# Reordering the S5 phase: impulse-response blocks computed after the state-input loop, the skip term added on TensorE, and the second C-times-power table built in slices

A Trainium2 kernel in raw Bass, reviewed for correctness before it was run.

## The reference

~~~python
import math
import jax, jax.numpy as jnp
from jax import lax
import numpy as np
D_MODEL = 1024
BATCH = 1
SEQ = 1024
DEPTH = 2
N_META = 16
N_A_LAYERS = DEPTH // 2
N_B_LAYERS = DEPTH - N_A_LAYERS
SSM_GROUP = 16
SSM_GROUPS = D_MODEL // SSM_GROUP
SSM_STATE = 64
DT_MIN = 1e-3
DT_MAX = 1e-1
HEAD_DIM = 64
N_Q_HEADS = D_MODEL // HEAD_DIM
N_KV_HEADS = 4
GQA_GROUP = N_Q_HEADS // N_KV_HEADS
KV_DIM = N_KV_HEADS * HEAD_DIM
WINDOW = 128
BLOCK = 128
PAD_FRONT = BLOCK - N_META
NEG = -1e30
N_EXPERT_GROUPS = 4
EXPERTS_PER_GROUP = 8
N_EXPERTS = N_EXPERT_GROUPS * EXPERTS_PER_GROUP
TOP_K = 2
D_EXPERT = D_MODEL // 2
MOE_BLOCK = 128
RMS_EPS = 1e-6
kernel_name = 'yoco_s5_swa_sink_hier_moe'
F32 = jnp.float32
def rmsnorm(x, g):
    xf = x.astype(F32)
    y = xf * lax.rsqrt(jnp.mean(xf * xf, axis=-1, keepdims=True) + RMS_EPS)
    return (y * g.astype(F32)).astype(x.dtype)
def s5_mixer(u, a_re, a_im, log_dt, b_re, b_im, c_re, c_im, d_skip, w_glu):
    bsz, L, _ = u.shape
    uf = u.astype(F32)
    ug = uf.reshape(bsz, L, SSM_GROUPS, SSM_GROUP).astype(jnp.complex64)
    lam = lax.complex(a_re.astype(F32), a_im.astype(F32))
    dt = jnp.exp(log_dt.astype(F32))[:, None]
    a_bar = jnp.exp(lam * dt)
    b = lax.complex(b_re.astype(F32), b_im.astype(F32))
    b_bar = ((a_bar - 1.0) / lam)[:, :, None] * b
    bu = jnp.einsum('blgc,gpc->blgp', ug, b_bar)
    a_seq = jnp.broadcast_to(a_bar, bu.shape)
    def combine(e1, e2):
        a1, s1 = e1
        a2, s2 = e2
        return a2 * a1, a2 * s1 + s2
    _, states = lax.associative_scan(combine, (a_seq, bu), axis=1)
    c = lax.complex(c_re.astype(F32), c_im.astype(F32))
    y = jnp.einsum('blgp,gcp->blgc', states, c).real.reshape(bsz, L, D_MODEL)
    z = jax.nn.gelu(y + d_skip.astype(F32) * uf).astype(u.dtype)
    val, gate = jnp.split(z @ w_glu, 2, axis=-1)
    return val * jax.nn.sigmoid(gate)
def to_blocks(t):
    t = jnp.pad(t, ((0, 0), (PAD_FRONT, 0)) + ((0, 0),) * (t.ndim - 2))
    return t.reshape((t.shape[0], t.shape[1] // BLOCK, BLOCK) + t.shape[2:])
def band_keys(tb):
    prev = jnp.pad(tb, ((0, 0), (1, 0), (0, 0), (0, 0), (0, 0)))[:, :-1]
    return jnp.concatenate([prev, tb], axis=2)
def shared_kv(h, w_kv, b_kv):
    bsz, L, _ = h.shape
    k, v = jnp.split(h @ w_kv + b_kv, 2, axis=-1)
    k = k.reshape(bsz, L, N_KV_HEADS, HEAD_DIM)
    v = v.reshape(bsz, L, N_KV_HEADS, HEAD_DIM)
    k_band = band_keys(to_blocks(k))
    v_band = band_keys(to_blocks(v))
    return k_band, v_band, k[:, :N_META], v[:, :N_META]
def swa_sink_attention(h, w_q, b_q, sinks, w_o, b_o, k_band, v_band, k_meta, v_meta):
    bsz, L, _ = h.shape
    q = (h @ w_q + b_q).reshape(bsz, L, N_KV_HEADS, GQA_GROUP, HEAD_DIM)
    qb = to_blocks(q)
    nb = qb.shape[1]
    scale = HEAD_DIM ** -0.5
    s_band = jnp.einsum('bnqkgd,bnskd->bnkgqs', qb, k_band).astype(F32) * scale
    s_meta = jnp.einsum('bnqkgd,bmkd->bnkgqm', qb, k_meta).astype(F32) * scale
    qpos = jnp.arange(nb)[:, None] * BLOCK + jnp.arange(BLOCK)[None, :]
    kpos = jnp.arange(nb)[:, None] * BLOCK - BLOCK + jnp.arange(2 * BLOCK)[None, :]
    diff = qpos[:, :, None] - kpos[:, None, :]
    band_ok = (kpos[:, None, :] >= BLOCK) & (diff >= 0) & (diff < WINDOW)
    mpos = PAD_FRONT + jnp.arange(N_META)
    meta_ok = mpos[None, None, :] <= qpos[:, :, None]
    s_band = jnp.where(band_ok[None, :, None, None], s_band, NEG)
    s_meta = jnp.where(meta_ok[None, :, None, None], s_meta, NEG)
    sink = sinks.astype(F32).reshape(1, 1, N_KV_HEADS, GQA_GROUP, 1, 1)
    sink = jnp.broadcast_to(sink, s_meta.shape[:-1] + (1,))
    probs = jax.nn.softmax(jnp.concatenate([sink, s_meta, s_band], axis=-1), axis=-1)
    p_meta = probs[..., 1:1 + N_META].astype(v_band.dtype)
    p_band = probs[..., 1 + N_META:].astype(v_band.dtype)
    o = (jnp.einsum('bnkgqm,bmkd->bnqkgd', p_meta, v_meta)
         + jnp.einsum('bnkgqs,bnskd->bnqkgd', p_band, v_band))
    o = o.reshape(bsz, nb * BLOCK, D_MODEL)[:, PAD_FRONT:]
    return o @ w_o + b_o
def hier_moe(h, w_grp, b_grp, w_exp, b_exp, w_gate, w_up, w_down):
    bsz, L, D = h.shape
    t = h.reshape(-1, D)
    T = t.shape[0]
    grp_prob = jax.nn.softmax((t @ w_grp + b_grp).astype(F32), axis=-1)
    p_g, g_idx = lax.top_k(grp_prob, 1)
    exp_logits = (t @ w_exp + b_exp).astype(F32).reshape(T, N_EXPERT_GROUPS, EXPERTS_PER_GROUP)
    sel_idx = jnp.broadcast_to(g_idx[:, :, None], (T, 1, EXPERTS_PER_GROUP))
    sel_logits = jnp.take_along_axis(exp_logits, sel_idx, axis=1)[:, 0]
    q_top, e_local = lax.top_k(jax.nn.softmax(sel_logits, axis=-1), TOP_K)
    q_top = q_top / jnp.sum(q_top, axis=-1, keepdims=True)
    gates = p_g * q_top
    experts = g_idx * EXPERTS_PER_GROUP + e_local
    n_assign = T * TOP_K
    flat_e = experts.reshape(-1)
    flat_tok = jnp.repeat(jnp.arange(T), TOP_K)
    flat_gate = gates.reshape(-1)
    order = jnp.argsort(flat_e)
    se = flat_e[order]
    stok = flat_tok[order]
    sgate = flat_gate[order]
    counts = jnp.bincount(flat_e, length=N_EXPERTS)
    padded = (counts + MOE_BLOCK - 1) // MOE_BLOCK * MOE_BLOCK
    pad_end = jnp.cumsum(padded)
    pad_start = pad_end - padded
    start = jnp.cumsum(counts) - counts
    dest = pad_start[se] + jnp.arange(n_assign) - start[se]
    n_rows = (n_assign // MOE_BLOCK + 1 + N_EXPERTS) * MOE_BLOCK
    n_blk = n_rows // MOE_BLOCK
    row_tok = jnp.full((n_rows,), T, dtype=jnp.int32).at[dest].set(stok)
    t_pad = jnp.concatenate([t, jnp.zeros((1, D), t.dtype)], axis=0)
    xb = t_pad[row_tok].reshape(n_blk, MOE_BLOCK, D)
    blk_e = jnp.minimum(jnp.searchsorted(pad_end, jnp.arange(n_blk) * MOE_BLOCK, side='right'),
                        N_EXPERTS - 1)
    def run_block(args):
        xblk, e = args
        hid = jax.nn.silu(xblk @ w_gate[e]) * (xblk @ w_up[e])
        return hid @ w_down[e]
    yb = lax.map(run_block, (xb, blk_e)).reshape(n_rows, D)
    contrib = yb[dest] * sgate[:, None].astype(yb.dtype)
    out = jnp.zeros_like(t).at[stok].add(contrib)
    return out.reshape(bsz, L, D)
def setup_inputs(seed: int = 0) -> dict:
    key = jax.random.key(seed)
    ks = iter(jax.random.split(key, 40))
    nrm = lambda shape, s: jax.random.normal(next(ks), shape, F32) * s
    G, P, C = SSM_GROUPS, SSM_STATE, SSM_GROUP
    a_im0 = jnp.pi * jnp.arange(P, dtype=F32)
    return {
        'x': nrm((BATCH, SEQ, D_MODEL), 1.0),
        'meta_tokens': nrm((N_META, D_MODEL), 1.0),
        'norm_mix': 1.0 + nrm((DEPTH, D_MODEL), 0.02),
        'norm_ffn': 1.0 + nrm((DEPTH, D_MODEL), 0.02),
        'norm_kv': 1.0 + nrm((D_MODEL,), 0.02),
        'norm_final': 1.0 + nrm((D_MODEL,), 0.02),
        'ssm_a_re': -0.5 * jnp.exp(nrm((N_A_LAYERS, G, P), 0.05)),
        'ssm_a_im': a_im0 + nrm((N_A_LAYERS, G, P), 0.01),
        'ssm_log_dt': jax.random.uniform(next(ks), (N_A_LAYERS, G), F32,
                                         minval=math.log(DT_MIN), maxval=math.log(DT_MAX)),
        'ssm_b_re': nrm((N_A_LAYERS, G, P, C), (2 * C) ** -0.5),
        'ssm_b_im': nrm((N_A_LAYERS, G, P, C), (2 * C) ** -0.5),
        'ssm_c_re': nrm((N_A_LAYERS, G, C, P), P ** -0.5),
        'ssm_c_im': nrm((N_A_LAYERS, G, C, P), P ** -0.5),
        'ssm_d': nrm((N_A_LAYERS, D_MODEL), 1.0),
        'ssm_w_glu': nrm((N_A_LAYERS, D_MODEL, 2 * D_MODEL), D_MODEL ** -0.5),
        'w_kv': nrm((D_MODEL, 2 * KV_DIM), D_MODEL ** -0.5),
        'b_kv': nrm((2 * KV_DIM,), 0.01),
        'w_q': nrm((N_B_LAYERS, D_MODEL, D_MODEL), D_MODEL ** -0.5),
        'b_q': nrm((N_B_LAYERS, D_MODEL), 0.01),
        'attn_sinks': nrm((N_B_LAYERS, N_Q_HEADS), 1.0),
        'w_o': nrm((N_B_LAYERS, D_MODEL, D_MODEL), D_MODEL ** -0.5),
        'b_o': nrm((N_B_LAYERS, D_MODEL), 0.01),
        'moe_w_grp': nrm((DEPTH, D_MODEL, N_EXPERT_GROUPS), D_MODEL ** -0.5),
        'moe_b_grp': nrm((DEPTH, N_EXPERT_GROUPS), 0.01),
        'moe_w_exp': nrm((DEPTH, D_MODEL, N_EXPERTS), D_MODEL ** -0.5),
        'moe_b_exp': nrm((DEPTH, N_EXPERTS), 0.01),
        'moe_w_gate': nrm((DEPTH, N_EXPERTS, D_MODEL, D_EXPERT), D_MODEL ** -0.5),
        'moe_w_up': nrm((DEPTH, N_EXPERTS, D_MODEL, D_EXPERT), D_MODEL ** -0.5),
        'moe_w_down': nrm((DEPTH, N_EXPERTS, D_EXPERT, D_MODEL), D_EXPERT ** -0.5),
    }
def reference(x, meta_tokens, norm_mix, norm_ffn, norm_kv, norm_final,
              ssm_a_re, ssm_a_im, ssm_log_dt, ssm_b_re, ssm_b_im, ssm_c_re, ssm_c_im,
              ssm_d, ssm_w_glu, w_kv, b_kv, w_q, b_q, attn_sinks, w_o, b_o,
              moe_w_grp, moe_b_grp, moe_w_exp, moe_b_exp, moe_w_gate, moe_w_up, moe_w_down):
    bsz = x.shape[0]
    meta = jnp.broadcast_to(meta_tokens[None].astype(x.dtype), (bsz, N_META, D_MODEL))
    h = jnp.concatenate([meta, x], axis=1)
    shared = None
    for layer in range(DEPTH):
        if layer < N_A_LAYERS:
            i = layer
            h = h + s5_mixer(rmsnorm(h, norm_mix[layer]), ssm_a_re[i], ssm_a_im[i], ssm_log_dt[i],
                             ssm_b_re[i], ssm_b_im[i], ssm_c_re[i], ssm_c_im[i],
                             ssm_d[i], ssm_w_glu[i])
        else:
            if shared is None:
                shared = shared_kv(rmsnorm(h, norm_kv), w_kv, b_kv)
            j = layer - N_A_LAYERS
            k_band, v_band, k_meta, v_meta = shared
            h = h + swa_sink_attention(rmsnorm(h, norm_mix[layer]), w_q[j], b_q[j], attn_sinks[j],
                                       w_o[j], b_o[j], k_band, v_band, k_meta, v_meta)
        h = h + hier_moe(rmsnorm(h, norm_ffn[layer]), moe_w_grp[layer], moe_b_grp[layer],
                         moe_w_exp[layer], moe_b_exp[layer], moe_w_gate[layer],
                         moe_w_up[layer], moe_w_down[layer])
    h = rmsnorm(h, norm_final)
    return h[:, N_META:]
_drawn_inputs = setup_inputs
def setup_inputs(seed=0):
    import zlib
    import numpy as np
    out = dict(_drawn_inputs(seed))
    spreads = {}
    factors = {'norm_kv': 3.253,
     'norm_final': 7.325,
     'ssm_a_re': 39.04,
     'b_q': 6.917,
     'attn_sinks': 5.462,
     'b_kv': 6.367,
     'b_o': 5.643}
    for name, (base, spread) in spreads.items():
        noise = np.random.default_rng([zlib.crc32(name.encode()), seed]).standard_normal(out[name].shape)
        drawn = base * np.exp(spread * noise) if base else spread * noise
        out[name] = __import__('jax').numpy.asarray(drawn.astype(out[name].dtype))
    for name, factor in factors.items():
        out[name] = (out[name] * factor).astype(out[name].dtype)
    return out
~~~

## The kernel before

This version passed the check below.

Parts that the change does not touch are left out, as marked.

~~~python
import math
from contextlib import ExitStack
import numpy as np
import concourse.bass as bass
from concourse import mybir
F32 = mybir.dt.float32
F32R = mybir.dt.float32r
I32 = mybir.dt.int32
U32 = mybir.dt.uint32
ALU = mybir.AluOpType
ACT = mybir.ActivationFunctionType
AX = mybir.AxisListType
D = 1024
SEQ = 1024
N_META = 16
T_ALL = SEQ + N_META
P = 128
DC = D // P
XT = SEQ // P
EPS = 1e-6
G = 64
C = 16
S = 64
J = G // 2
L = 8
NCH = T_ALL // L
BLK = 13
NBLK = NCH // BLK
HW = (2 * L - 1) * C
LOG2E = 1.4426950408889634
LN2_A, LN2_B = 0.693359375, -2.12194440e-4
TWO_PI_A = 6.28125
TWO_PI_B = 2 * math.pi - TWO_PI_A
ROUND = 12582912.0
FACT = [1.0 / math.factorial(n) for n in range(8)]
# ... lines 36 to 39 left out
def semaphore_source(nc, ctx, prefix):
# ... lines 41 to 44 left out
    def sem(name):
        sems.append(nc.alloc_semaphore(name=prefix + name))
        return sems[-1]
    ctx.callback(clear)
    return sem
def make_identity(nc, pool, ident, sem):
    nc.gpsimd.memset(ident[:], 0.0).then_inc(sem, 1)
    pool.wait_ge(sem, 1)
    nc.gpsimd.affine_select(out=ident[:], in_=ident[:], compare_op=ALU.not_equal, fill=1.0, base=0,
                            pattern=[[-1, P]], channel_multiplier=1).then_inc(sem, 1)
def phase_ssm(nc, t):
    NT = XT + 1
    W = BLK - 1
    NH = G // 4
    NY = 2 * -(-J // 3)
    POOL_BLOCKS = (3, 6, 9)
    JC = J * C
    with ExitStack() as ctx:
        def sb(name, shape, dt=F32):
            return ctx.enter_context(nc.sbuf_tensor("ssm_" + name, shape, dt))
# ... lines 65 to 74 left out
        ptmp = reg2[:, 4096:4096 + L * J].rearrange("p (k j) -> p k j", j=J)
        tmp = reg2[:, 0:(L + 1) * JC].rearrange("p (j k c) -> p j k c", k=L + 1, c=C)
        st = reg2[:, :].rearrange("p (a n) -> p a n", n=NCH + 1)
        st4 = reg2[:, :].rearrange("p (q j n) -> p q j n", q=2, j=J)
        reg3 = sb("reg3", [P, G * NCH])
        ut = reg3[:, :].rearrange("p (c s n) -> p c s n", c=DC, s=L)
        tm = reg3[:, 0:G * P].rearrange("p (g m) -> p g m", g=G)
        ca_x = reg3[:, 0:(L + 1) * JC]
        bb_st = reg3[:, (L + 1) * JC:(L + 3) * JC].rearrange("p (r j c) -> p r j c", r=2, c=C)
        reg4 = sb("reg4", [P, G * NCH])
        uc = reg4[:, :].rearrange("p (g n) -> p g n", g=G)
        xin = reg4[:, 0:2 * D].rearrange("p (b d) -> p b d", b=2)
        xn = reg4[:, 2 * D:4 * D].rearrange("p (b d) -> p b d", b=2)
        gmix = reg4[:, 4 * D:5 * D]
        sq = reg4[:, 5 * D:6 * D]
        CW = 6 * J * W
        reg5 = sb("reg5", [P, 2 * CW])
        b_re, b_im, bb_re, bb_im, c_re, c_im = (
            reg5[:, q * JC:(q + 1) * JC].rearrange("p (j c) -> p j c", c=C) for q in range(6))
# ... lines 94 to 109 left out
        pst = ctx.enter_context(nc.psum_tensor("ssm_pst", [P, 2, D], F32))
        psr = ctx.enter_context(nc.psum_tensor("ssm_psr", [P, 4, 512], F32))
# ... lines 112 to 114 left out
        h_out = [sem(f"h_out{b}") for b in range(2)]
        ident_step, consts_set, pads_set, pool_step, dve_step = (
            sem(x) for x in ("ident_step", "consts_set", "pads_set", "pool_step", "dve_step"))
        squares_done, rstd_done, xn_done, xt_done, ut_done = (
            sem(x) for x in ("squares_done", "rstd_done", "xn_done", "xt_done", "ut_done"))
        dt_ready, angle_ready, trig_done, aq_ready, aq_t, ct_done, c_copied = (
            sem(x) for x in ("dt_ready", "angle_ready", "trig_done", "aq_ready", "aq_t", "ct_done", "c_copied"))
        powers_done, bbar_done, ca_done, v_prod, v_done = (
            sem(x) for x in ("powers_done", "bbar_done", "ca_done", "v_prod", "v_done"))
        h_mm, h_tail, h_head, vt_mm, vt_done, x_mm, st_in, st_done = (
            sem(x) for x in ("h_mm", "h_tail", "h_head", "vt_mm", "vt_done", "x_mm", "st_in", "st_done"))
        slot0_set, carries_done, corr_pool, y_mm, z_done = (
            sem(x) for x in ("slot0_set", "carries_done", "corr_pool", "y_mm", "z_done"))
        ca_crossed, ca_stacked, st_crossed, st_stacked = (
            sem(x) for x in ("ca_crossed", "ca_stacked", "st_crossed", "st_stacked"))
        def h_groups(q):
            g0 = 8 * (q // 2) + q % 2
            return slice(g0, g0 + 7, 2)
        def y_groups(y):
            g0 = 6 * (y // 2) + y % 2
# ... lines 135 to 138 left out
        def _(sp):
# ... lines 140 to 154 left out
            sp.dma_start(dcol[:, :], t["ssm_d"][0].rearrange("(g c) -> c g", c=C),
                         allow_slow_non_contiguous=True).then_inc(b_in, 16)
            for i in range(2, NT):
                sp.wait_ge(xn_done, i - 1)
# ... lines 159 to 161 left out
            for c in range(DC):
                sp.dma_start(u_dram[c * P:(c + 1) * P], ut[:, c]).then_inc(ut_out, 16)
            sp.wait_ge(ut_out, 16 * DC)
            for q in range(L):
                sp.dma_start(uc[q * C:(q + 1) * C],
                             u_dram.rearrange("(g c) s n -> s c g n", c=C)[L - 1 - q]).then_inc(uc_in, 16)
            lo_half, hi_half = slice(0, S), slice(S, P)
            sp.wait_ge(ca_done, 1)
            sp.dma_start(ca_x[lo_half], ca_re[hi_half].rearrange("p j k c -> p (j k c)")).then_inc(ca_crossed, 16)
            sp.wait_ge(bbar_done, 2)
            for r, half in enumerate((lo_half, hi_half)):
                sp.dma_start(bb_st[lo_half, r], bb_re[half]).then_inc(ca_crossed, 16)
                sp.dma_start(bb_st[hi_half, r], bb_im[half]).then_inc(ca_crossed, 16)
            sp.wait_ge(ca_done, 2)
            sp.dma_start(ca_x[hi_half], ca_ni[lo_half].rearrange("p j k c -> p (j k c)")).then_inc(ca_crossed, 16)
            for q in range(NH):
                sp.wait_ge(h_tail, q + 1)
                sp.wait_ge(h_head, q + 1)
                sp.dma_start(h_dram[:, h_groups(q), :], hbuf[:, q % 2]).then_inc(h_out[q % 2], 16)
            for b in range(2):
                sp.wait_ge(h_out[b], 16 * NH // 2)
            for q in range(L):
                sp.dma_start(tm[q * C:(q + 1) * C], h_dram[:, :, q * C:q * C + P]).then_inc(tm_in, 16)
            sp.wait_ge(st_done, 1)
            sp.wait_ge(corr_pool, len(POOL_BLOCKS))
            sp.wait_ge(slot0_set, 1)
            sp.dma_start(st_x[lo_half], st4[hi_half, 0, :, 0:NCH]).then_inc(st_crossed, 16)
            sp.dma_start(st_x[hi_half], st4[lo_half, 1, :, 0:NCH]).then_inc(st_crossed, 16)
            for half in range(2):
                g0, g1 = half * (G // 2), (half + 1) * (G // 2)
# ... lines 192 to 197 left out
        def _(pool):
            nc.gpsimd.memset(mhalf[:], -0.5).then_inc(consts_set, 1)
            nc.gpsimd.memset(halfpi[:], math.pi / 2).then_inc(consts_set, 1)
            make_identity(nc, pool, ident, ident_step)
            nc.gpsimd.memset(hbuf[:], 0.0).then_inc(pads_set, 1)
            pool.wait_ge(consts_set, 2)
            for i in range(NT):
# ... lines 205 to 211 left out
            pool.wait_ge(powers_done, 1)
            pool.wait_ge(bbar_done, 2)
            for k in range(L):
                for dst, b in ((v_re, bb_re), (v_im, bb_im)):
                    last = nc.gpsimd.tensor_tensor(dst[:, :, k, :], b,
                                                   pw_r[:, k, :].unsqueeze(2).to_broadcast([P, J, C]), ALU.mult)
                last.then_inc(v_prod, 1)
            pool.wait_ge(ca_crossed, 16 * 6)
            nc.gpsimd.tensor_copy(ca_ni[0:S].rearrange("p j k c -> p (j k c)"), ca_x[0:S]).then_inc(ca_stacked, 1)
            pool.wait_ge(carries_done, 1)
            step = NT
            pr = reg5[:, CW:CW + 4 * J * W].rearrange("p (q a j i) -> p q a j i", q=2, a=2, i=W)
            sm = reg5[:, CW + 4 * J * W:2 * CW].rearrange("p (q j i) -> p q j i", q=2, i=W)
            for b in POOL_BLOCKS:
                for q in range(2):
                    for a in range(2):
                        last = nc.gpsimd.tensor_tensor(
                            pr[:, q, a], rot[:, q, a, :, 0:W],
                            st4[:, a, :, b * BLK:b * BLK + 1].to_broadcast([P, J, W]), ALU.mult)
# ... lines 231 to 242 left out
        def _(act):
# ... lines 244 to 249 left out
            for part, dst in enumerate((c_re, c_im)):
                nc.scalar.copy(dst.rearrange("p j c -> p (j c)"), psr[:, part, :]).then_inc(c_copied, 1)
            def squares(i):
                n = tile_rows(i)
# ... lines 254 to 263 left out
                    src = src.rearrange("p c (n s) -> p c s n", s=L)
                    for c in range(4):
                        last = nc.scalar.copy(ut[:, 4 * h + c, :, n0:n0 + n // L], src[:, c])
                    last.then_inc(ut_done, 1)
            squares(0)
            for i in range(NT):
                if i + 1 < NT:
                    squares(i + 1)
                store_transposed(i)
            act.wait_ge(ca_crossed, 16 * 6)
            nc.scalar.copy(ca_re[S:P].rearrange("p j k c -> p (j k c)"), ca_x[S:P]).then_inc(ca_stacked, 1)
            act.wait_ge(pads_set, 1)
            for q in range(NH):
                act.wait_ge(h_mm, q + 1)
                if q >= 2:
                    act.wait_ge(h_out[q % 2], 16 * (q // 2))
                nc.scalar.copy(hbuf[:, q % 2, :, L * C:],
                               psr[0:C, q % 4, :].rearrange("p (g m) -> p g m", g=4)[:, :, C:]).then_inc(h_tail, 1)
            act.wait_ge(v_done, 2)
            for j in range(J):
                act.wait_ge(x_mm, j + 1)
                nc.scalar.copy(st4[:, :, j, 1:], psr[:, 2 + j % 2, 0:2 * NCH].rearrange("p (q n) -> p q n", q=2)
                               ).then_inc(st_in, 1)
            act.wait_ge(st_crossed, 32)
            nc.scalar.copy(st4[S:P, 0, :, 0:NCH], st_x[S:P]).then_inc(st_stacked, 1)
            for y in range(NY):
                gs = y_groups(y)
                act.wait_ge(y_mm, y + 1)
                nc.scalar.activation(z[:, gs[0]:gs[-1] + 1:2, :], psr[:, y % 4, 0:len(gs) * NCH].rearrange(
                    "p (g n) -> p g n", n=NCH), ACT.Gelu_apprx_tanh).then_inc(z_done, 1)
        @block.vector
        def _(dve):
# ... lines 296 to 300 left out
            V = nc.vector
# ... lines 302 to 324 left out
            R = [lam[:, q, :] for q in range(20)]
# ... lines 326 to 371 left out
            for m in (1, 2, 4):
                cmul(pw_r[:, m + 1:2 * m + 1], pw_i[:, m + 1:2 * m + 1], pw_r[:, 1:m + 1], pw_i[:, 1:m + 1],
                     pw_r[:, m], pw_i[:, m], m)
            V.tensor_scalar(pw_n[:, :, :], pw_i[:, :, :], -1.0, None, ALU.mult).then_inc(powers_done, 1)
            dve.wait_ge(b_in, 16 * 5)
            qr, qi = (aq[:, 2 + q].unsqueeze(2).to_broadcast([P, J, C]) for q in range(2))
            t1 = tmp[:, :, L, :]
            V.tensor_tensor(bb_re, b_re, qr, ALU.mult)
            link(V.tensor_tensor(t1, b_im, qi, ALU.mult))
            V.tensor_tensor(bb_re, bb_re, t1, ALU.subtract).then_inc(bbar_done, 1)
            dve.wait_ge(bbar_done, 1)
            V.tensor_tensor(bb_im, b_re, qi, ALU.mult)
# ... lines 384 to 393 left out
            link(last)
            dve.wait_ge(c_copied, 2)
            K1 = L + 1
            def over_k(x, k):
                return x.unsqueeze(2).to_broadcast([P, J, k, C])
            def over_c(x, k):
                return x[:, 0:k].rearrange("p k j -> p j k").unsqueeze(3).to_broadcast([P, J, k, C])
            V.tensor_tensor(ca_re[:], over_k(c_re, K1), over_c(pw_r, K1), ALU.mult)
            link(V.tensor_tensor(tmp, over_k(c_im, K1), over_c(pw_i, K1), ALU.mult))
            V.tensor_tensor(ca_re[:], ca_re[:], tmp, ALU.subtract).then_inc(ca_done, 1)
            dve.wait_ge(ca_done, 1)
            V.tensor_tensor(ca_ni[:], over_k(c_re, K1), over_c(pw_n, K1), ALU.mult)
            link(V.tensor_tensor(tmp, over_k(c_im, K1), over_c(pw_r, K1), ALU.mult))
            dve.wait_ge(ident_step, 2)
            V.tensor_tensor(dd, ident[0:C, 0:C].unsqueeze(1).to_broadcast([C, G, C]),
                            dcol[:, :].unsqueeze(2).to_broadcast([C, G, C]), ALU.mult)
            V.tensor_tensor(ca_ni[:], ca_ni[:], tmp, ALU.subtract).then_inc(ca_done, 1)
            dve.wait_ge(ca_done, 2)
            def heads(q0, q1):
                dve.wait_ge(pads_set, 1)
                for q in range(q0, q1):
                    dve.wait_ge(h_tail, q + 1)
                    if q >= 2:
                        dve.wait_ge(h_out[q % 2], 16 * (q // 2))
                    V.tensor_tensor(hbuf[:, q % 2, :, (L - 1) * C:L * C],
                                    psr[0:C, q % 4, :].rearrange("p (g m) -> p g m", g=4)[:, :, 0:C],
                                    dd[:, h_groups(q)], ALU.add).then_inc(h_head, 1)
            dve.wait_ge(v_prod, L)
            for v, b, sub in ((v_re, bb_im, True), (v_im, bb_re, False)):
                link(V.tensor_tensor(tmp[:, :, 0:L], over_k(b, L), over_c(pw_i, L), ALU.mult))
                V.tensor_tensor(v, v, tmp[:, :, 0:L], ALU.subtract if sub else ALU.add).then_inc(v_done, 1)
                dve.wait_ge(v_done, 1 if sub else 2)
            V.memset(st[:, :, 0:1], 0.0).then_inc(slot0_set, 1)
            heads(0, NH)
            for j in range(J):
                dve.wait_ge(vt_mm, j + 1)
                if j >= 2:
                    dve.wait_ge(x_mm, j - 1)
                V.tensor_copy(vt[:, j % 2, :], pst[:, j % 2, 0:2 * P]).then_inc(vt_done, 1)
            dve.wait_ge(st_in, J)
            def rotate_add(i_rot, src, dst, m):
                pr = reg5[:, 0:4 * J * m].rearrange("p (q a m) -> p q a m", q=2, a=2 * J)
                pr4 = reg5[:, 0:4 * J * m].rearrange("p (q a m) -> p q a m", q=2, a=2)
                sm = reg5[:, 4 * J * m:6 * J * m].rearrange("p (q m) -> p q m", q=2)
                rt = rot[:, :, :, :, i_rot:i_rot + 1].rearrange("p q a j o -> p q (a j) o").to_broadcast([P, 2, 2 * J, m])
                link(V.tensor_tensor(pr, rt, src.unsqueeze(1).to_broadcast([P, 2, 2 * J, m]), ALU.mult))
                link(V.tensor_tensor(sm, pr4[:, :, 0], pr4[:, :, 1], ALU.add))
                link(V.tensor_tensor(dst, dst, sm.rearrange("p q (j m) -> p (q j) m", m=m), ALU.add))
            for i in range(1, BLK):
                end = (NBLK - 1) * BLK + 1
                rotate_add(0, st[:, :, i:i + end:BLK], st[:, :, 1 + i:1 + i + end:BLK], NBLK)
            for b in range(1, NBLK):
                rotate_add(BLK - 1, st[:, :, b * BLK:b * BLK + 1], st[:, :, (b + 1) * BLK:(b + 1) * BLK + 1], 1)
            V.memset(ptiny[:], 0.0).then_inc(carries_done, 1)
            pr = reg5[:, 0:4 * J * W].rearrange("p (q a i) -> p q a i", q=2, a=2 * J)
            pr4 = reg5[:, 0:4 * J * W].rearrange("p (q a m) -> p q a m", q=2, a=2)
            sm = reg5[:, 4 * J * W:6 * J * W].rearrange("p (q m) -> p q m", q=2)
            for b in range(1, NBLK):
# ... lines 452 to 457 left out
                link(V.tensor_tensor(dst, dst, sm.rearrange("p q (j i) -> p (q j) i", i=W), ALU.add))
            V.memset(ptiny[:], 0.0).then_inc(st_done, 1)
            dve.wait_ge(st_crossed, 32)
            V.tensor_copy(st4[0:S, 1, :, 0:NCH], st_x[0:S]).then_inc(st_stacked, 1)
        @block.tensor
        def _(pe):
            T = nc.tensor
# ... lines 465 to 474 left out
            for i in range(NT):
                n = tile_rows(i)
                pe.wait_ge(xn_done, i + 1)
                if i >= 2:
                    pe.wait_ge(ut_done, 2 * (i - 1))
                for c in range(DC):
                    last = T.transpose(pst[:, i % 2, c * P:c * P + n], xn[0:n, i % 2, c * P:(c + 1) * P],
                                       ident[0:n, 0:n])
                last.then_inc(xt_done, 1)
            pe.wait_ge(ca_stacked, 2)
            for q in range(NH):
                if q < 2:
                    pe.wait_ge(c_copied, 2)
                elif q >= 4:
                    pe.wait_ge(h_tail, q - 3)
                    pe.wait_ge(h_head, q - 3)
                r = q % 2
                for gi in range(4):
                    j = 4 * (q // 2) + gi
                    last = T.matmul(psr[0:C, q % 4, gi * P:(gi + 1) * P], bb_st[:, r, j, :],
                                    (ca_re, ca_ni)[r][:, j, 0:L, :].rearrange("p k c -> p (k c)"),
                                    start=True, stop=True)
                last.then_inc(h_mm, 1)
            pe.wait_ge(v_done, 2)
            pe.wait_ge(ut_done, 2 * NT)
            pe.wait_ge(uc_in, 16 * L)
            pe.wait_ge(h_tail, NH)
            pe.wait_ge(h_head, NH)
            for j in range(J + 1):
                if j < J:
                    if j >= 2:
                        pe.wait_ge(vt_done, j - 1)
                    for q, v in enumerate((v_re, v_im)):
                        last = T.transpose(pst[:, j % 2, q * P:(q + 1) * P],
                                           v[:, j].rearrange("p k c -> p (k c)"), ident[:])
                    last.then_inc(vt_mm, 1)
                if j >= 1:
                    i = j - 1
                    pe.wait_ge(vt_done, i + 1)
                    if i >= 2:
                        pe.wait_ge(st_in, i - 1)
                    for r in range(2):
                        for q in range(2):
                            last = T.matmul(psr[r * S:(r + 1) * S, 2 + i % 2, q * NCH:(q + 1) * NCH],
                                            vt[:, i % 2, q * P + r * S:q * P + (r + 1) * S],
                                            uc[:, 2 * i + r, :], start=True, stop=True)
                    last.then_inc(x_mm, 1)
            pe.wait_ge(tm_in, 16 * L)
            pe.wait_ge(st_stacked, 2)
            for y in range(NY):
                if y >= 4:
                    pe.wait_ge(z_done, y - 3)
                for k, g in enumerate(y_groups(y)):
                    r, j = g % 2, g // 2
                    out = psr[:, y % 4, k * NCH:(k + 1) * NCH]
                    T.matmul(out, tm[:, g, :], uc[:, g, :], start=True, stop=False)
                    last = T.matmul(out, (ca_re, ca_ni)[r][:, j, 1:, :].rearrange("p k c -> p (k c)"),
                                    st4[:, r, j, 0:NCH], start=False, stop=True)
                last.then_inc(y_mm, 1)
def phase_glu(nc, t):
    NT = XT + 1
    NQ = 4
    QW = D // NQ
    BANKS = 6
    h, z_dram = t["h"], t["z_dram"]
    w_glu = t["ssm_w_glu"][0].rearrange("(p c) (v q m) -> p c v q m", c=DC, v=2, q=NQ)
    with ExitStack() as ctx:
        def sb(name, shape, dt=F32):
            return ctx.enter_context(nc.sbuf_tensor("glu_" + name, shape, dt))
# ... lines 544 to 550 left out
        acc = ctx.enter_context(nc.psum_tensor("glu_acc", [P, BANKS, 512], F32))
# ... lines 552 to 603 left out
        def _(dve):
            V = nc.vector
            def split_w(q):
                for half in range(2):
                    dve.wait_ge(w_hi_done, 2 * q + half + 1)
                    cs = slice(4 * half, 4 * half + 4)
                    V.tensor_tensor(w_lo[:, q % 2, cs, :], w_raw[:, half].rearrange("p c v m -> p c (v m)"),
                                    w_hi[:, q % 2, cs, :].bitcast(F32), ALU.subtract).then_inc(w_lo_done, 1)
            for c in range(DC):
                dve.wait_ge(z_hi_done, c + 1)
                V.tensor_tensor(z_lo[:, c, :].rearrange("p (n s) -> p n s", s=L),
                                z_raw[:, c % 2].rearrange("p s n -> p n s"),
                                z_hi[:, c, :].bitcast(F32).rearrange("p (n s) -> p n s", s=L),
                                ALU.subtract).then_inc(z_lo_done, 1)
                if c == 1:
                    split_w(0)
# ... lines 620 to 660 left out
N_GRP = 4
E_GRP = 8
N_EXP = N_GRP * E_GRP
F = D // 2
FC = F // P
RT = -(-T_ALL // P)
NO_TOKEN = 8192
def phase_moe(nc, t, layer, out=None):
    NT = XT + 1 if layer == 0 else XT
    last_layer = out is not None
    KC = DC // 2
    FW = FC // 2
    COLS = RT * N_EXP
    ROWS = SEQ + (N_META if layer == 0 else 0)
    XB = 3
    NB = 6
# ... lines 677 to 681 left out
    with ExitStack() as ctx:
        def sb(name, shape, dt=F32):
            return ctx.enter_context(nc.sbuf_tensor(f"moe{layer}_{name}", shape, dt))
        def ps(name, banks):
            return ctx.enter_context(nc.psum_tensor(f"moe{layer}_{name}", [P, banks * 512], F32))
# ... lines 687 to 828 left out
        def _(pool):
            G_ = nc.gpsimd
# ... lines 831 to 839 left out
            def link(ins):
                ins.then_inc(pool_step, 1)
                n_pool[0] += 1
                pool.wait_ge(pool_step, n_pool[0])
            def iota(dst, pattern, base, mult):
                n = int(np.prod([c for _, c in pattern]))
                link(G_.iota(iota_i[:, 0:n], pattern=pattern, base=base, channel_multiplier=mult))
# ... lines 847 to 866 left out
            for k in range(3):
                n = first_pieces(k)
                pool.wait_ge(hi_done, n + 1)
                G_.tensor_tensor(lo[:, n % 3, :], raw[:, k, :], hi[:, n % 3, :].bitcast(F32),
                                 ALU.subtract).then_inc(lo_done, 3 if k == 0 else 1)
            pool.wait_ge(list_ready, 1)
            for b in range(XB):
                pool.wait_ge(xn_out[b], 16 * ((NT + XB - 1 - b) // XB))
            n_q = pool.value_load(n_more[0:1, 0:1], min_val=0, max_val=N_EXP) + N_EXP
            pool.wait_ge(iotas_set, 1)
            def column(dst, idx, tile, step):
                pool.wait_ge(list_ready, 1)
                c = pool.value_load(tile_col[0:1, bass.ds(tile, 1)], min_val=0, max_val=COLS - 1)
                G_.tensor_copy(dst[:, :], idx[:, bass.ds(c, 1)]).then_inc(ix_step, 1)
                pool.wait_ge(ix_step, step)
                G_.tensor_tensor(unit[:, 0:1], mhalf[:, :], mhalf[:, :], ALU.mult)
            last_x, last_y = pool.to_reg(ROWS - 1), pool.to_reg(2 * ROWS - 1)
            def gather(tile, step):
                column(gi, idx_in, tile, step)
                G_.indirect_dma_start(xg[:, :], None, xn_dram[:, :],
                                      bass.IndirectOffsetOnAxis(gi[:, :].bitcast(U32), 0),
                                      bounds_check=last_x, oob_is_err=False).then_inc(xg_in, 16)
            def scatter(tile, step):
                column(si, idx_out, tile, step)
                G_.indirect_dma_start(y_dram[:, :], bass.IndirectOffsetOnAxis(si[:, :].bitcast(U32), 0),
                                      y[:, :], None,
                                      bounds_check=last_y, oob_is_err=False).then_inc(y_out, 16)
                pool.wait_ge(y_out, tile * 16 + 16)
                G_.tensor_tensor(unit[:, 1:2], mhalf[:, :], mhalf[:, :], ALU.mult).then_inc(y_free, 1)
# ... lines 896 to 914 left out
        def _(act):
            A = nc.scalar
# ... lines 917 to 935 left out
            for k in range(3):
                act.wait_ge(raw_in[k], 16)
                A.copy(hi[:, first_pieces(k) % 3, :], raw[:, k, :]).then_inc(hi_done, 3 if k == 0 else 1)
            act.wait_ge(list_ready, 1)
            n_q = act.value_load(n_more[0:1, 0:1], min_val=0, max_val=N_EXP) + N_EXP
            def split_hi(number, k, loads):
                act.wait_ge(raw_in[k], loads)
                act.wait_ge(w_used, number - 2)
                A.copy(hi[:, slot(number, k), :], raw[:, k, :]).then_inc(hi_done, 1)
            def slot(number, k):
                return number % 3 if isinstance(number, int) else k % 3
            def x_hi_part(e):
                act.wait_ge(xt_mm, e + 1)
                A.copy(x_hi[:, :, :].rearrange("p c m -> p (c m)"), ps_xt[:, :]).then_inc(xt_hi, 1)
            def silu_of(e):
                act.wait_ge(w_used, 4 if isinstance(e, int) and e == 0 else e * 6 + 2)
                A.activation(silu[:, :], ps_g[:, :], ACT.Silu).then_inc(silu_done, 1)
            def hidden_hi_part(e):
                act.wait_ge(ht_mm, e + 1)
                A.copy(h_hi[:, :, :].rearrange("p c m -> p (c m)"), ps_ht[:, :]).then_inc(ht_hi, 1)
            def store_y(e, used):
                act.wait_ge(w_used, used)
                act.wait_ge(y_free, e + 1)
                A.copy(y[:, :], ps_y[:, :]).then_inc(y_done, 1)
            x_hi_part(0)
            split_hi(first_pieces(3), 3, 16)
# ... lines 962 to 982 left out
            for k in range(2):
                act.wait_ge(raw_in[4 + k], n_q * 16)
                act.wait_ge(w_used, n_q * 6 + k - 2)
                A.copy(hi[:, k, :], raw[:, 4 + k, :]).then_inc(hi_done, 1)
            hidden_hi_part(n_q - 1)
            store_y(n_q - 2, n_q * 6)
# ... lines 989 to 996 left out
        def _(dve):
            V = nc.vector
# ... lines 999 to 1035 left out
            first_max(lg_g, N_GRP, col["gmax"][:, :], w4[:, :, :], ohg[:, :, :])
            V.tensor_tensor(eg[:, :, :], lg_g, over_last(col["gmax"][:, :], N_GRP), ALU.subtract).then_inc(exp_ready, 1)
            big4 = big[:, :, :].rearrange("p i (g e) -> p i g e", g=N_GRP)
            link(V.tensor_tensor(big4, lg[:, :, N_GRP:].rearrange("p i (g e) -> p i g e", g=N_GRP),
# ... lines 1040 to 1043 left out
            first_max(sel[:, :, :], E_GRP, col["m2"][:, :], w8[:, :, :], oh2[:, :, :])
            V.tensor_tensor(col["e2"][:, :], col["m2"][:, :], col["m1"][:, :], ALU.subtract).then_inc(exp_ready, 1)
            if NT > XT:
                link(V.tensor_scalar(col["tmpc"][:, 0:1], iota_p1[:, :], float(N_META), None, ALU.is_le))
# ... lines 1048 to 1110 left out
            def split_lo(number, k, slot):
                dve.wait_ge(hi_done, number + 1)
                V.tensor_tensor(lo[:, slot, :], raw[:, k, :], hi[:, slot, :].bitcast(F32),
                                ALU.subtract).then_inc(lo_done, 1)
            def x_lo_part(e):
                dve.wait_ge(xt_hi, e + 1)
                V.tensor_tensor(x_lo[:, :, :].rearrange("p c m -> p (c m)"), ps_xt[:, :],
                                x_hi[:, :, :].bitcast(F32).rearrange("p c m -> p (c m)"),
                                ALU.subtract).then_inc(xt_lo, 1)
            def hidden(e):
                dve.wait_ge(silu_done, e + 1)
                dve.wait_ge(w_used, 6 if isinstance(e, int) and e == 0 else e * 6 + 4)
                V.tensor_tensor(hid[:, :], ps_u[:, :], silu[:, :], ALU.mult).then_inc(hid_done, 1)
            def hidden_lo_part(e):
                dve.wait_ge(ht_hi, e + 1)
                V.tensor_tensor(h_lo[:, :, :].rearrange("p c m -> p (c m)"), ps_ht[:, :],
                                h_hi[:, :, :].bitcast(F32).rearrange("p c m -> p (c m)"),
                                ALU.subtract).then_inc(ht_lo, 1)
            x_lo_part(0)
            dve.wait_ge(lo_done, first_pieces(2) + 1)
# ... lines 1131 to 1171 left out
        def _(pe):
            T = nc.tensor
# ... lines 1174 to 1201 left out
            T.matmul(ps_ht[:, 0:NT * N_EXP], tri[:], m2, start=True, stop=True)
            T.matmul(ps_m[:, 0:NT * N_EXP], ones[:], m2, start=True, stop=True).then_inc(pfx_mm, 1)
            for m in range(2 * NT):
                i, k = m % NT, m // NT
# ... lines 1206 to 1209 left out
            T.transpose(ps_ht[0:1, 0:P], over[:, 0:1], ident[:])
            T.transpose(ps_ht[0:1, P:2 * P], over[:, 1:2], ident[:]).then_inc(over_t, 1)
            pe.wait_ge(list_ready, 1)
            n_q = pe.value_load(n_more[0:1, 0:1], min_val=0, max_val=N_EXP) + N_EXP
# ... lines 1214 to 1266 left out
DH = 64
N_KV = 4
N_HEADS = D // DH
GQA = N_HEADS // N_KV
KV = N_KV * DH
NEG = -1e30
SC_W = N_META + 2 * P
TOK = XT * P + N_META
def phase_project(nc, t):
    NT = XT + 1
    NP = 2 * KV // P + DC
    K_P, V_P = KV // P, 2 * KV // P
# ... lines 1279 to 1281 left out
    with ExitStack() as ctx:
        def sb(name, shape, dt=F32):
            return ctx.enter_context(nc.sbuf_tensor("prj_" + name, shape, dt))
# ... lines 1285 to 1298 left out
        ps_x = ctx.enter_context(nc.psum_tensor("prj_ps_x", [P, 2, D], F32))
        acc = ctx.enter_context(nc.psum_tensor("prj_acc", [P, 4, 512], F32))
# ... lines 1301 to 1317 left out
        def _(sp):
# ... lines 1319 to 1321 left out
            for dst, src in ((g_kv, t["norm_kv"]), (g_q, t["norm_mix"][1])):
                sp.dma_start(dst[:, :], src.rearrange("(p c) -> p c", c=DC)).then_inc(gains_in, 16)
            for n in range(3):
                load(n)
            sp.dma_start(bk[:, :], t["b_kv"][0:KV].rearrange("(c p) -> p c", p=P),
                         allow_slow_non_contiguous=True).then_inc(bias_in, 16)
            sp.dma_start(bq[:, :], t["b_q"][0].rearrange("(c p) -> p c", p=P),
                         allow_slow_non_contiguous=True).then_inc(bias_in, 16)
            sp.dma_start(bv[:, :], t["b_kv"][KV:].partition_broadcast(P)).then_inc(bias_in, 16)
            for n in range(3, NP):
# ... lines 1332 to 1341 left out
        def _(pool):
# ... lines 1343 to 1346 left out
            def gain(n):
                g = g_kv if n < V_P else g_q
                pool.wait_ge(w_in[n % 3], 16 * (n // 3 + 1))
                nc.gpsimd.tensor_tensor(raw[:, n % 3], raw[:, n % 3],
                                        g[:, :].unsqueeze(2).to_broadcast([P, DC, P]), ALU.mult).then_inc(gained, 1)
            for i in range(NT):
                n = tile_rows(i)
# ... lines 1354 to 1364 left out
        def _(act):
# ... lines 1366 to 1371 left out
            def split_w(n):
                act.wait_ge(gained, n + 1)
                if n >= 2:
                    act.wait_ge(acc_done, jobs_before(V_P if K_P <= n - 2 < V_P else n - 1))
                nc.scalar.copy(w_hi[:, n % 2], raw[:, n % 3]).then_inc(w_hi_done, 1)
            squares(0)
            for i in range(NT):
# ... lines 1379 to 1387 left out
        def _(dve):
            V = nc.vector
            def split_w(n):
                dve.wait_ge(w_hi_done, n + 1)
                V.tensor_tensor(w_lo[:, n % 2], raw[:, n % 3], w_hi[:, n % 2].bitcast(F32),
                                ALU.subtract).then_inc(w_lo_done, 1)
            def lo_part(i):
                n = tile_rows(i)
                dve.wait_ge(xt_hi, i + 1)
                V.tensor_tensor(x_lo[:, :, i * P:i * P + n],
                                ps_x[:, i % 2, :].rearrange("p (c m) -> p c m", c=DC)[:, :, 0:n],
                                x_hi[:, :, i * P:i * P + n].bitcast(F32), ALU.subtract).then_inc(xt_lo, 1)
            for i in range(NT):
                n = tile_rows(i)
# ... lines 1402 to 1434 left out
        def _(pe):
            T = nc.tensor
# ... lines 1437 to 1468 left out
def phase_attend(nc, t):
    H2 = 2
    NS = XT * DC
    h, q_t, k_t, v_sb = t["h"], t["q_t"], t["k_t"], t["v_sb"]
    with ExitStack() as ctx:
        def sb(name, shape, dt=F32):
            return ctx.enter_context(nc.sbuf_tensor("att_" + name, shape, dt))
        def ps(name, shape):
            return ctx.enter_context(nc.psum_tensor("att_" + name, shape, F32))
# ... lines 1478 to 1515 left out
        def _(pool):
            make_identity(nc, pool, ident, ident_step)
            G_ = nc.gpsimd
# ... lines 1519 to 1525 left out
            for s in range(NS):
                c, i = s % DC, s // DC
                if s >= 2:
                    pool.wait_ge(exp_done, 2 * (s - 1))
                G_.tensor_copy(sm[:, s % 2, :, 0:1], sinks[:, 2 * c:2 * c + 2].unsqueeze(2)).then_inc(sink_set, 1)
                if c == 1:
                    if i == 0:
# ... lines 1533 to 1535 left out
        def _(act):
            A = nc.scalar
# ... lines 1538 to 1545 left out
            def copy_weights(s):
# ... lines 1547 to 1550 left out
                A.copy(pt[:, s % 2, :, 0:w], ps_t[:, :, 0:w])
                A.copy(pt[0:N_META, s % 2, :, 2 * P:], ps_t[0:N_META, :, 2 * P:3 * P]).then_inc(pt_done, 1)
            def o_hi_part(s):
                c, i = s % DC, s // DC
                act.wait_ge(pv_mm, s + 1)
                if i >= 2 and c == 0:
                    act.wait_ge(y_mm, 2 * (i - 1))
                A.copy(o_hi[:, i % 2, c, :], ps_o[:, 0:P]).then_inc(o_hi_done, 1)
            for s in range(NS):
                if s >= 2:
# ... lines 1561 to 1564 left out
                if s < DC:
                    act.wait_ge(w_in[s % 2], 16 * (s // 2 + 1))
                    A.copy(wo_hi[:, s, :], raw[:, s % 2, :]).then_inc(w_hi_done, 1)
            o_hi_part(NS - 2)
            copy_weights(NS - 1)
            o_hi_part(NS - 1)
        @block.vector
        def _(dve):
            V = nc.vector
            def scores(s):
# ... lines 1575 to 1578 left out
                V.tensor_tensor(sm[:, s % 2, :, 1:1 + w], ps_s[:, 2 * (s % 2):2 * (s % 2) + 2, 0:w],
                                mask[:, 0:w].unsqueeze(1).to_broadcast([P, H2, w]), ALU.add).then_inc(sm_done, 1)
                dve.wait_ge(sm_done, s + 1)
                dve.wait_ge(sink_set, s + 1)
# ... lines 1583 to 1623 left out
        def _(pe):
            T = nc.tensor
# ... lines 1626 to 1690 left out
def program(nc, arrays):
    t = {name: nc.dram_tensor(name, a.shape, F32, kind="ExternalInput").ap() for name, a in arrays.items()}
    out = nc.dram_tensor("out", (1, SEQ, D), F32, kind="ExternalOutput").ap()
    for name, shape in (("u_dram", [D, L, NCH]), ("h_dram", [C, G, HW]), ("z_dram", [D, L, NCH]),
                        ("xn_dram0", [T_ALL, D]), ("y_dram0", [2 * T_ALL, D]),
                        ("xn_dram1", [SEQ, D]), ("y_dram1", [2 * SEQ, D])):
        t[name] = nc.dram_tensor(name, shape, F32).ap()
    phase_ssm(nc, t)
    with ExitStack() as ctx:
        t["h"] = ctx.enter_context(nc.sbuf_tensor("h", [P, XT + 1, D], F32))
        phase_glu(nc, t)
        phase_moe(nc, t, 0)
        with ExitStack() as att:
            t["q_t"] = att.enter_context(nc.sbuf_tensor("q_t", [P, DC, SEQ], F32))
            t["k_t"] = att.enter_context(nc.sbuf_tensor("k_t", [P, N_KV, TOK], F32))
            t["v_sb"] = att.enter_context(nc.sbuf_tensor("v_sb", [P, XT + 1, KV], F32))
# ... lines 1707 to 1718 left out
~~~

## The change

The change takes the building of the Toeplitz blocks (`h_mm`, `hbuf`, `h_dram`) off the path in front of the state-input loop, so that these matmuls, copies and DMAs overlap the VectorE scan. The diagonal skip term `dd` is added in PSUM by a small identity matmul, so one ScalarE copy per step replaces the ScalarE tail and the VectorE head. `ca_ni` is built in 24 small steps between the `vt` copies. Its scratch is the new `ca_t` in `reg3`, because `tmp` shares memory with the states that ScalarE is already writing.

~~~diff
--- before.py
+++ after.py
@@ -80,8 +80,10 @@
         ut = reg3[:, :].rearrange("p (c s n) -> p c s n", c=DC, s=L)
         tm = reg3[:, 0:G * P].rearrange("p (g m) -> p g m", g=G)
         ca_x = reg3[:, 0:(L + 1) * JC]
         bb_st = reg3[:, (L + 1) * JC:(L + 3) * JC].rearrange("p (r j c) -> p r j c", r=2, c=C)
+        ca_t = reg3[:, (L + 3) * JC:(L + 3) * JC + (L + 1) * JC // 8].rearrange(
+            "p (j k c) -> p j k c", k=L + 1, c=C)
         reg4 = sb("reg4", [P, G * NCH])
         uc = reg4[:, :].rearrange("p (g n) -> p g n", g=G)
         xin = reg4[:, 0:2 * D].rearrange("p (b d) -> p b d", b=2)
         xn = reg4[:, 2 * D:4 * D].rearrange("p (b d) -> p b d", b=2)
@@ -120,10 +122,10 @@
         dt_ready, angle_ready, trig_done, aq_ready, aq_t, ct_done, c_copied = (
             sem(x) for x in ("dt_ready", "angle_ready", "trig_done", "aq_ready", "aq_t", "ct_done", "c_copied"))
         powers_done, bbar_done, ca_done, v_prod, v_done = (
             sem(x) for x in ("powers_done", "bbar_done", "ca_done", "v_prod", "v_done"))
-        h_mm, h_tail, h_head, vt_mm, vt_done, x_mm, st_in, st_done = (
-            sem(x) for x in ("h_mm", "h_tail", "h_head", "vt_mm", "vt_done", "x_mm", "st_in", "st_done"))
+        h_mm, h_copied, vt_mm, vt_done, x_mm, st_in, st_done = (
+            sem(x) for x in ("h_mm", "h_copied", "vt_mm", "vt_done", "x_mm", "st_in", "st_done"))
         slot0_set, carries_done, corr_pool, y_mm, z_done = (
             sem(x) for x in ("slot0_set", "carries_done", "corr_pool", "y_mm", "z_done"))
         ca_crossed, ca_stacked, st_crossed, st_stacked = (
             sem(x) for x in ("ca_crossed", "ca_stacked", "st_crossed", "st_stacked"))
@@ -174,10 +176,9 @@
                 sp.dma_start(bb_st[hi_half, r], bb_im[half]).then_inc(ca_crossed, 16)
             sp.wait_ge(ca_done, 2)
             sp.dma_start(ca_x[hi_half], ca_ni[lo_half].rearrange("p j k c -> p (j k c)")).then_inc(ca_crossed, 16)
             for q in range(NH):
-                sp.wait_ge(h_tail, q + 1)
-                sp.wait_ge(h_head, q + 1)
+                sp.wait_ge(h_copied, q + 1)
                 sp.dma_start(h_dram[:, h_groups(q), :], hbuf[:, q % 2]).then_inc(h_out[q % 2], 16)
             for b in range(2):
                 sp.wait_ge(h_out[b], 16 * NH // 2)
             for q in range(L):
@@ -217,8 +218,9 @@
                                                    pw_r[:, k, :].unsqueeze(2).to_broadcast([P, J, C]), ALU.mult)
                 last.then_inc(v_prod, 1)
             pool.wait_ge(ca_crossed, 16 * 6)
             nc.gpsimd.tensor_copy(ca_ni[0:S].rearrange("p j k c -> p (j k c)"), ca_x[0:S]).then_inc(ca_stacked, 1)
+            pool.wait_ge(h_mm, NH)
             pool.wait_ge(carries_done, 1)
             step = NT
             pr = reg5[:, CW:CW + 4 * J * W].rearrange("p (q a j i) -> p q a j i", q=2, a=2, i=W)
             sm = reg5[:, CW + 4 * J * W:2 * CW].rearrange("p (q j i) -> p q j i", q=2, i=W)
@@ -269,22 +271,22 @@
             for i in range(NT):
                 if i + 1 < NT:
                     squares(i + 1)
                 store_transposed(i)
+            act.wait_ge(v_done, 2)
+            for j in range(J):
+                act.wait_ge(x_mm, j + 1)
+                nc.scalar.copy(st4[:, :, j, 1:], psr[:, 2 + j % 2, 0:2 * NCH].rearrange("p (q n) -> p q n", q=2)
+                               ).then_inc(st_in, 1)
             act.wait_ge(ca_crossed, 16 * 6)
             nc.scalar.copy(ca_re[S:P].rearrange("p j k c -> p (j k c)"), ca_x[S:P]).then_inc(ca_stacked, 1)
             act.wait_ge(pads_set, 1)
             for q in range(NH):
                 act.wait_ge(h_mm, q + 1)
                 if q >= 2:
                     act.wait_ge(h_out[q % 2], 16 * (q // 2))
-                nc.scalar.copy(hbuf[:, q % 2, :, L * C:],
-                               psr[0:C, q % 4, :].rearrange("p (g m) -> p g m", g=4)[:, :, C:]).then_inc(h_tail, 1)
-            act.wait_ge(v_done, 2)
-            for j in range(J):
-                act.wait_ge(x_mm, j + 1)
-                nc.scalar.copy(st4[:, :, j, 1:], psr[:, 2 + j % 2, 0:2 * NCH].rearrange("p (q n) -> p q n", q=2)
-                               ).then_inc(st_in, 1)
+                nc.scalar.copy(hbuf[:, q % 2, :, (L - 1) * C:],
+                               psr[0:C, q % 4, :].rearrange("p (g m) -> p g m", g=4)).then_inc(h_copied, 1)
             act.wait_ge(st_crossed, 32)
             nc.scalar.copy(st4[S:P, 0, :, 0:NCH], st_x[S:P]).then_inc(st_stacked, 1)
             for y in range(NY):
                 gs = y_groups(y)
@@ -401,36 +403,43 @@
             V.tensor_tensor(ca_re[:], over_k(c_re, K1), over_c(pw_r, K1), ALU.mult)
             link(V.tensor_tensor(tmp, over_k(c_im, K1), over_c(pw_i, K1), ALU.mult))
             V.tensor_tensor(ca_re[:], ca_re[:], tmp, ALU.subtract).then_inc(ca_done, 1)
             dve.wait_ge(ca_done, 1)
-            V.tensor_tensor(ca_ni[:], over_k(c_re, K1), over_c(pw_n, K1), ALU.mult)
-            link(V.tensor_tensor(tmp, over_k(c_im, K1), over_c(pw_r, K1), ALU.mult))
             dve.wait_ge(ident_step, 2)
-            V.tensor_tensor(dd, ident[0:C, 0:C].unsqueeze(1).to_broadcast([C, G, C]),
-                            dcol[:, :].unsqueeze(2).to_broadcast([C, G, C]), ALU.mult)
-            V.tensor_tensor(ca_ni[:], ca_ni[:], tmp, ALU.subtract).then_inc(ca_done, 1)
-            dve.wait_ge(ca_done, 2)
-            def heads(q0, q1):
-                dve.wait_ge(pads_set, 1)
-                for q in range(q0, q1):
-                    dve.wait_ge(h_tail, q + 1)
-                    if q >= 2:
-                        dve.wait_ge(h_out[q % 2], 16 * (q // 2))
-                    V.tensor_tensor(hbuf[:, q % 2, :, (L - 1) * C:L * C],
-                                    psr[0:C, q % 4, :].rearrange("p (g m) -> p g m", g=4)[:, :, 0:C],
-                                    dd[:, h_groups(q)], ALU.add).then_inc(h_head, 1)
+            link(V.tensor_tensor(dd, ident[0:C, 0:C].unsqueeze(1).to_broadcast([C, G, C]),
+                                 dcol[:, :].unsqueeze(2).to_broadcast([C, G, C]), ALU.mult))
+            def ca_ni_step(n):
+                js = slice(n // 3 * (J // 8), (n // 3 + 1) * (J // 8))
+                shape = [P, J // 8, K1, C]
+                def product(dst, c_, pw):
+                    return V.tensor_tensor(dst, c_[:, js].unsqueeze(2).to_broadcast(shape),
+                                           pw.rearrange("p k j -> p j k")[:, js].unsqueeze(3).to_broadcast(shape),
+                                           ALU.mult)
+                if n % 3 == 0:
+                    product(ca_ni[:, js], c_re, pw_n)
+                elif n % 3 == 1:
+                    link(product(ca_t, c_im, pw_r))
+                else:
+                    last = V.tensor_tensor(ca_ni[:, js], ca_ni[:, js], ca_t, ALU.subtract)
+                    if n == 23:
+                        last.then_inc(ca_done, 1)
+                    else:
+                        link(last)
             dve.wait_ge(v_prod, L)
             for v, b, sub in ((v_re, bb_im, True), (v_im, bb_re, False)):
                 link(V.tensor_tensor(tmp[:, :, 0:L], over_k(b, L), over_c(pw_i, L), ALU.mult))
                 V.tensor_tensor(v, v, tmp[:, :, 0:L], ALU.subtract if sub else ALU.add).then_inc(v_done, 1)
                 dve.wait_ge(v_done, 1 if sub else 2)
             V.memset(st[:, :, 0:1], 0.0).then_inc(slot0_set, 1)
-            heads(0, NH)
             for j in range(J):
                 dve.wait_ge(vt_mm, j + 1)
                 if j >= 2:
                     dve.wait_ge(x_mm, j - 1)
                 V.tensor_copy(vt[:, j % 2, :], pst[:, j % 2, 0:2 * P]).then_inc(vt_done, 1)
+                if j == 0:
+                    dve.wait_ge(ut_out, 16 * DC)
+                if 4 <= j < 28:
+                    ca_ni_step(j - 4)
             dve.wait_ge(st_in, J)
             def rotate_add(i_rot, src, dst, m):
                 pr = reg5[:, 0:4 * J * m].rearrange("p (q a m) -> p q a m", q=2, a=2 * J)
                 pr4 = reg5[:, 0:4 * J * m].rearrange("p (q a m) -> p q a m", q=2, a=2)
@@ -438,8 +447,9 @@
                 rt = rot[:, :, :, :, i_rot:i_rot + 1].rearrange("p q a j o -> p q (a j) o").to_broadcast([P, 2, 2 * J, m])
                 link(V.tensor_tensor(pr, rt, src.unsqueeze(1).to_broadcast([P, 2, 2 * J, m]), ALU.mult))
                 link(V.tensor_tensor(sm, pr4[:, :, 0], pr4[:, :, 1], ALU.add))
                 link(V.tensor_tensor(dst, dst, sm.rearrange("p q (j m) -> p (q j) m", m=m), ALU.add))
+            dve.wait_ge(ca_crossed, 16 * 6)
             for i in range(1, BLK):
                 end = (NBLK - 1) * BLK + 1
                 rotate_add(0, st[:, :, i:i + end:BLK], st[:, :, 1 + i:1 + i + end:BLK], NBLK)
             for b in range(1, NBLK):
@@ -480,27 +490,11 @@
                 for c in range(DC):
                     last = T.transpose(pst[:, i % 2, c * P:c * P + n], xn[0:n, i % 2, c * P:(c + 1) * P],
                                        ident[0:n, 0:n])
                 last.then_inc(xt_done, 1)
-            pe.wait_ge(ca_stacked, 2)
-            for q in range(NH):
-                if q < 2:
-                    pe.wait_ge(c_copied, 2)
-                elif q >= 4:
-                    pe.wait_ge(h_tail, q - 3)
-                    pe.wait_ge(h_head, q - 3)
-                r = q % 2
-                for gi in range(4):
-                    j = 4 * (q // 2) + gi
-                    last = T.matmul(psr[0:C, q % 4, gi * P:(gi + 1) * P], bb_st[:, r, j, :],
-                                    (ca_re, ca_ni)[r][:, j, 0:L, :].rearrange("p k c -> p (k c)"),
-                                    start=True, stop=True)
-                last.then_inc(h_mm, 1)
             pe.wait_ge(v_done, 2)
             pe.wait_ge(ut_done, 2 * NT)
             pe.wait_ge(uc_in, 16 * L)
-            pe.wait_ge(h_tail, NH)
-            pe.wait_ge(h_head, NH)
             for j in range(J + 1):
                 if j < J:
                     if j >= 2:
                         pe.wait_ge(vt_done, j - 1)
@@ -518,8 +512,23 @@
                             last = T.matmul(psr[r * S:(r + 1) * S, 2 + i % 2, q * NCH:(q + 1) * NCH],
                                             vt[:, i % 2, q * P + r * S:q * P + (r + 1) * S],
                                             uc[:, 2 * i + r, :], start=True, stop=True)
                     last.then_inc(x_mm, 1)
+            pe.wait_ge(ca_stacked, 2)
+            pe.wait_ge(c_copied, 2)
+            pe.wait_ge(st_in, J)
+            for q in range(NH):
+                if q >= 4:
+                    pe.wait_ge(h_copied, q - 3)
+                r = q % 2
+                for gi in range(4):
+                    j = 4 * (q // 2) + gi
+                    T.matmul(psr[0:C, q % 4, gi * P:(gi + 1) * P], bb_st[:, r, j, :],
+                             (ca_re, ca_ni)[r][:, j, 0:L, :].rearrange("p k c -> p (k c)"),
+                             start=True, stop=False)
+                    last = T.matmul(psr[0:C, q % 4, gi * P:gi * P + C], ident[0:C, 0:C], dd[:, 2 * j + r, :],
+                                    start=False, stop=True)
+                last.then_inc(h_mm, 1)
             pe.wait_ge(tm_in, 16 * L)
             pe.wait_ge(st_stacked, 2)
             for y in range(NY):
                 if y >= 4:
~~~

## The check

The check is the build for the chip, then a run in the instruction-level simulator with its race detector on. The run must end, and the outputs must be finite and agree with the reference within bounds. The ways it can end:

A. it passes
B. a data race: two accesses to the same memory (SBUF, PSUM or DRAM) that nothing orders, a PSUM bank conflict among them
C. a semaphore race: a wait that different increments can meet, or an increment or clear that is not ordered with a wait and can change what the wait sees
D. deadlock or hang: instructions wait on each other for ever, whether the build finds the cycle, the simulator stops, or the run times out
E. NaN or inf turns up in an output or on the way
F. wrong values: finite, but they differ from the reference by more than the check allows
G. a read of memory that was never written or still holds another tile's data, or an access out of bounds
H. the build refuses the kernel: no space, an operand or instruction that the hardware rules do not allow, or a check of the builder such as low-precision accumulation
I. the chip stops the program with an error

## The review, before the run

**Scratch `ca_t`.** It spans `reg3` columns 5632 to 6208, after `ca_x` (0:4608) and `bb_st` (4608:5632), and inside `ut` and `tm`.
- The `ut` readers are the `u_dram` DMAs. `dve.wait_ge(ut_out, 16 * DC)` at j = 0 precedes the first `ca_t` write at j = 5.
- `tm` overwrites it later. The last `ca_t` read is step 23, which raises `ca_done` to 2, and SP waits for that long before the `tm` DMAs. Safe.

**`ca_ni` slices.** `4 <= j < 28` gives n = 0..23, which is eight slices of four j, so all 32 are covered.
- Shapes agree at [P, 4, 9, 16].
- The unlinked first product is followed by a linked one before the subtract, as in the old code.
- Each `ca_t` read is linked before the next write, except step 23, which signals `ca_done`.
- Only step 23 makes the second `ca_done` increment, so SP cannot read `ca_ni` early.

**`reg5`.** `c_re` and `c_im` (2048:3072) now live through the j loop. In the visible code nothing writes there before the rotations.
- `rotate_add` writes 0:1920, over `bb_re` and `bb_im`, which SP's DMAs read. The new `dve.wait_ge(ca_crossed, 16 * 6)` covers this, and there are exactly six such DMAs.
- Pool's corrections write 2304:4608. `pool.wait_ge(h_mm, NH)` protects `dd`, now read by PE and probably placed there. `carries_done` protects `c_re` and `c_im`.

**`reg2`.** `tmp` is last read before `v_done` reaches 2, and ScalarE waits for that before writing `st4`. The slot-0 memset is disjoint from `st4[..., 1:]`.

**PSUM banks.** The x matmuls use `psr` banks 2 and 3.
- `v_done` 2 implies `c_copied` 2 through VectorE. From i = 2, `st_in` i − 1 frees the bank.
- The h matmuls wait for `c_copied` 2 and `st_in` 32, and from q = 4 for `h_copied` q − 3, which is the copy of q − 4.
- The y matmuls wait for `tm_in`. SP issues those DMAs only after every `h_out`, hence after every `h_copied`.

**Accumulation.** Four groups share one bank. By the Trainium skill's PSUM page, a start clears written-bits over the whole bank in that quadrant but leaves the data. Each 16-column `dd` matmul directly follows its own 128-column start, so its bits are set and it adds. The next start does not touch those values. The group starts on 128 columns and stops on 16. The same page says the last-matmul flag has no effect, so only an extra simulator rule on group shape would object.

**Values.** g = 2j + r = 8(q//2) + 2gi + q%2, which matches `h_groups(q)`. Identity times `dd` reproduces the old head addition. The single copy writes `hbuf` columns 112:240, which is 128 wide. The zero prefix is ordered by `pads_set`.

**Ordering of `dd`.** VectorE links it before `ca_done` 2. Then SP, `ca_crossed`, `ca_stacked` and PE follow in a chain.

**Deadlock.** The j loop needs `v_done`, `uc_in`, `ut_done` and `ut_out`, and its own handshakes such as `st_in`.
- SP issues the `uc` loads before it blocks on `ca_done` 2.
- Pool makes its `ca_stacked` copy before it waits for `h_mm`. ScalarE makes its own after finishing the j loop.
- The h loop needs only PE, ScalarE and SP. Pool and VectorE then finish the scan. No cycle.

**Semaphores.** The `h_out` waits have one DMA in flight per parity. `ut_out` and `ca_crossed` are waited on at their full totals. The unpack has seven names for seven strings.

**Least trust.** The elided storage of `pw_r`, `pw_n`, `dd` and `vt`. `pw_r` and `pw_n` are now read during the state writes, so a home inside `reg2` would be a race. The careful alias waits elsewhere argue against that. Second is the 128-column start closed by a 16-column stop.

A 80%, B 6%, C 1%, D 2%, E 1%, F 2%, G 3%, H 4%, I 1%.
Forecast: A.

## The result

The version passed the check.

## Why

The run passed, so every ordering the check can test held. Most of it can be followed in the printed lines. No run with a part left out is shown, so each slip below is reasoned and not run.

**ScalarE order against the cycle.** `ca_done` reaches 2 only in `ca_ni_step(23)`, at VectorE trip j = 27. SP's last `ca_crossed` DMA waits for that. On ScalarE the loop that raises `st_in` now stands before `act.wait_ge(ca_crossed, 16 * 6)`. Left in the old order, ScalarE would stop at that wait with `st_in` at 0. PE issues the x matmuls for i = 0 and 1, then waits for `st_in` 1. VectorE at j = 4 waits for `vt_mm` 5, which stands at 4 because PE's transposes for j = 4 come after that wait, so no `ca_ni` step runs: a deadlock.

**Pool order.** Pool's `ca_stacked` copy stands before `pool.wait_ge(h_mm, NH)`, and PE's `pe.wait_ge(ca_stacked, 2)` stands before the h matmuls. With Pool's two lines exchanged, Pool and PE would wait on each other.

**Scratch.** The old `tmp` lies in `reg2`, which also holds `st4`, and ScalarE writes `st4` during the j loop. `ca_t` takes `reg3` columns 5632 to 6208, past `ca_x` and `bb_st`. `dve.wait_ge(ut_out, 16 * DC)` orders it after SP's reads of `ut`. SP loads `tm` over it only after `ca_done` 2 and all the `h_out` waits. Keeping `tmp` would have let VectorE write over states that ScalarE stores in the same loop, some of them with no order between the two.

**`reg5`.** `rotate_add` with m = 10 writes columns 0 to 1920. `bb_re` and `bb_im` fill 1024 to 2048 and are the sources of four SP DMAs. `dve.wait_ge(ca_crossed, 16 * 6)` waits for the full total of six DMAs. `c_re` and `c_im` at 2048 to 3072 are read by VectorE only in steps that precede the rotations, and Pool's corrections wait for `carries_done`.

**Accumulation.** The four groups of a step share one bank and the partitions 0 to 15. The `dd` matmul has `start=False` and directly follows its own product, so its columns are marked written and it adds. Each later `start=True` clears the marks of finished groups and leaves their data, as the Trainium skill's "PSUM — Partial Sum Buffer" states. Had all four products been issued before the four `dd` matmuls, on a chip only the last group's marks would remain, and the first 16 columns of each of the first three would have been overwritten with `dd`: wrong values there.

**Indices.** `dd[:, 2 * j + r, :]` gives group 8(q//2) + 2gi + q%2, the same as `h_groups(q)`. One copy fills `hbuf` columns 112 to 240, the old head and tail together.

**Bank reuse.** Banks 2 and 3 pass from the x matmuls to the h matmuls after `pe.wait_ge(st_in, J)`. From q = 4, `h_copied` q − 3 marks the copy of step q − 4.

**Not settled.** The storage of `dd`, `pw_r`, `pw_n`, `vt` and `st_x` is left out, so the need for `pool.wait_ge(h_mm, NH)` cannot be shown. `st_in` J may already follow from ScalarE's program order before its `ca_stacked` increment. Whether the version is faster is not run.

## On a chip

The pass does not time the kernel, and it does not show the real PSUM marks in a bank where four groups start in turn and a 16-column matmul closes a 128-column group. The Trainium skill's "PSUM — Partial Sum Buffer" reports rules measured on trn2 under which this order adds correctly; no chip run of this kernel is shown.

## The review in hindsight

The forecast was right. The deciding step was to follow each alias to its last reader and its next writer with column numbers: `ca_t` at 5632 to 6208, the rotations at 0 to 1920 over `bb_re` and `bb_im`, and Pool at 2304 to 4608. Counting exactly six DMAs behind `ca_crossed` closed the most dangerous of these. The accumulation was also settled by the order of instructions: the `dd` matmul "directly follows its own 128-column start".

One supporting clause is not shown to do any work. The review sets "`v_done` 2 implies `c_copied` 2 through VectorE" beside the x matmuls on banks 2 and 3, but the `c_copied` copies read `psr[:, part, :]` with part 0 and 1. Any write to banks 2 and 3 before the x loop is in lines left out, so the printed code does not show that the clause clears the first use of them.

The deadlock paragraph reaches the right answer but gives the order without the counts. The strongest point, that ScalarE's j loop had to move in front of `ca_crossed`, is only implied. Its doubt about `pw_r` and `pw_n` was fair, since their storage is not printed, and the run reported no race there.

## What to carry to other kernels

When work moves later in a kernel, list every buffer whose life it lengthens, compute the column ranges of its aliases, and find the wait that now stands between the last reader and the next writer. Check on every engine that the code raising a semaphore stands before any wait that depends on it, with counts at the first trip that could stall. When an addition becomes an accumulating matmul in a shared PSUM bank, each group has to finish before the next start in that bank and quadrant, because a start clears the written marks of the whole bank there but not the data.
